# A change to a kernel

A Trainium2 kernel in Tile. Each change is traced through the code before it is run; then its result is given, and at the end why.

## The inputs

From the reference program:

~~~python
D_MODEL = 1024
BATCH = 1
SEQ = 1024
DEPTH = 1
N_MIXERS = 2
N_ATTN_LAYERS = (DEPTH + N_MIXERS - 1) // N_MIXERS
N_FOURIER_LAYERS = DEPTH // N_MIXERS
N_DIFF_HEADS = 8
DIFF_HEAD_DIM = D_MODEL // N_DIFF_HEADS // 2
DIFF_V_DIM = 2 * DIFF_HEAD_DIM
Q_BLOCK = 128
N_FOURIER_GROUPS = 4
FOURIER_GROUP_DIM = D_MODEL // N_FOURIER_GROUPS
N_EXPERT_GROUPS = 4
EXPERTS_PER_GROUP = 4
N_EXPERTS = N_EXPERT_GROUPS * EXPERTS_PER_GROUP
EXPERT_TOP_K = 2
D_EXPERT = D_MODEL // 2
N_ADA = 6
ADA_INIT_SCALE = 0.5
EPS = 1e-6
kernel_name = "hybrid_diffattn_fnet_hmoe_adaln"
_drawn_inputs = setup_inputs
def setup_inputs(seed: int = 0) -> dict:
    key = jax.random.key(seed)
    ks = jax.random.split(key, 24)
    D = D_MODEL
    def nrm(k, shape, scale):
        return jax.random.normal(k, shape, jnp.float32) * scale
    return {
        "x": nrm(ks[0], (BATCH, SEQ, D), 1.0),
        "c": nrm(ks[1], (BATCH, D), 1.0),
        "ada_w": nrm(ks[2], (DEPTH, D, N_ADA * D), ADA_INIT_SCALE * D ** -0.5),
        "ada_b": nrm(ks[3], (DEPTH, N_ADA * D), 0.02),
        "norm_mix": 1.0 + nrm(ks[4], (DEPTH, D), 0.02),
        "norm_ffn": 1.0 + nrm(ks[5], (DEPTH, D), 0.02),
        "attn_w_in": nrm(ks[6], (N_ATTN_LAYERS, D, 3 * D), D ** -0.5),
        "attn_lam_q1": nrm(ks[7], (N_ATTN_LAYERS, DIFF_HEAD_DIM), 0.1),
        "attn_lam_k1": nrm(ks[8], (N_ATTN_LAYERS, DIFF_HEAD_DIM), 0.1),
        "attn_lam_q2": nrm(ks[9], (N_ATTN_LAYERS, DIFF_HEAD_DIM), 0.1),
        "attn_lam_k2": nrm(ks[10], (N_ATTN_LAYERS, DIFF_HEAD_DIM), 0.1),
        "attn_subln": 1.0 + nrm(ks[11], (N_ATTN_LAYERS, DIFF_V_DIM), 0.02),
        "attn_w_out": nrm(ks[12], (N_ATTN_LAYERS, N_DIFF_HEADS * DIFF_V_DIM, D), (N_DIFF_HEADS * DIFF_V_DIM) ** -0.5),
        "fourier_w_in": nrm(ks[13], (N_FOURIER_LAYERS, D, D), D ** -0.5),
        "fourier_w_out": nrm(ks[14], (N_FOURIER_LAYERS, D, D), D ** -0.5),
        "router_group_w": nrm(ks[15], (DEPTH, D, N_EXPERT_GROUPS), D ** -0.5),
        "router_group_b": nrm(ks[16], (DEPTH, N_EXPERT_GROUPS), 0.01),
        "router_expert_w": nrm(ks[17], (DEPTH, D, N_EXPERT_GROUPS, EXPERTS_PER_GROUP), D ** -0.5),
        "router_expert_b": nrm(ks[18], (DEPTH, N_EXPERT_GROUPS, EXPERTS_PER_GROUP), 0.01),
        "expert_w_gate": nrm(ks[19], (DEPTH, N_EXPERTS, D, D_EXPERT), D ** -0.5),
        "expert_w_up": nrm(ks[20], (DEPTH, N_EXPERTS, D, D_EXPERT), D ** -0.5),
        "expert_w_down": nrm(ks[21], (DEPTH, N_EXPERTS, D_EXPERT, D), D_EXPERT ** -0.5),
        "norm_final": 1.0 + nrm(ks[22], (D,), 0.02),
    }
def setup_inputs(seed=0):
    import zlib
    import numpy as np
    out = dict(_drawn_inputs(seed))
    spreads = {}
    factors = {'norm_mix': 8.0,
     'norm_ffn': 5.288,
     'attn_lam_q1': 41.56,
     'attn_lam_k1': 60.744,
     'attn_lam_q2': 8.0,
     'attn_lam_k2': 8.0,
     'attn_subln': 7.882,
     'router_group_b': 8.0,
     'router_expert_b': 8.0,
     'norm_final': 8.038}
    for name, (base, spread) in spreads.items():
        noise = np.random.default_rng([zlib.crc32(name.encode()), seed]).standard_normal(out[name].shape)
        drawn = base * np.exp(spread * noise) if base else spread * noise
        out[name] = __import__('jax').numpy.asarray(drawn.astype(out[name].dtype))
    for name, factor in factors.items():
        out[name] = (out[name] * factor).astype(out[name].dtype)
    return out
~~~

## The kernel

This version passes the check below. Parts that the changes do not touch are left out, as marked.

~~~python
import concourse.bass as bass
import concourse.tile as tile
from concourse import mybir
F32 = mybir.dt.float32
F32R = mybir.dt.float32r
BF = mybir.dt.bfloat16
F16 = mybir.dt.float16
I32 = mybir.dt.int32
AF = mybir.ActivationFunctionType
OP = mybir.AluOpType
AX = mybir.AxisListType
PSUM = bass.MemoryType.PSUM
DRAM = bass.MemoryType.DRAM
P = 128
S = 1024
D = 1024
KT = D // P
TB = S // P
H = 8
DH = 64
G = 4
E = 4
NE = G * E
F = 512
EPS = 1e-6
LAM_INIT = 0.2
PAD_ROWS = P
def f(ap):
    return ap.bitcast(F32)
def build(tc, x, c, ada_w, ada_b, norm_mix, norm_ffn, w_in, lq1, lk1, lq2, lk2, subln, w_out,
# ... lines 31 to 37 left out
    def bcast(row):
        return row.to_broadcast([P, row.shape[-1]])
    const = tc.alloc_tile_pool(name="const", bufs=1)
    dram = tc.alloc_tile_pool(name="dram", bufs=1, space=DRAM)
    od = dram.tile([H, P, S], F32, name="od")
    h2d = dram.tile([S + PAD_ROWS, D], F32, name="h2d")
    accd = dram.tile([S + PAD_ROWS, D], F32, name="accd")
    modd = dram.tile([4, D], F32, name="modd")
# ... lines 46 to 48 left out
    ident = const.tile([P, P], F32, name="ident")
    epst = const.tile([P, 1], F32, name="epst")
    scol = const.tile([P, KT], F32, name="scol")
    shcol = const.tile([P, KT], F32, name="shcol")
    gcol = const.tile([P, 1], F32, name="gcol")
    nlam = const.tile([P, 1], F32, name="nlam")
    L = const.tile([P, TB, 20], F32, name="L")
    hpool = tc.alloc_tile_pool(name="hT", bufs=1)
    hH = hpool.tile([P, KT, S], F32R, name="hH", tag="hH")
    hL = hpool.tile([P, KT, S], F32R, name="hL", tag="hL")
    wpool = tc.alloc_tile_pool(name="w", bufs=2)
    WB = 2
    negd_pool = tc.alloc_tile_pool(name="negd", bufs=1)
    negd = negd_pool.tile([P, 1920], F16, name="negd")
    ones = negd_pool.tile([P, P], F32, name="ones")
    onesm = negd_pool.tile([P, P], F32, name="onesm")
    cols = negd_pool.tile([P, 40], F32, name="cols")
    ps = tc.alloc_tile_pool(name="ps", bufs=1, space=PSUM)
    st = tc.alloc_tile_pool(name="start", bufs=1)
    def ps_s():
        return ps.tile([P, S], F32, name="S", bufs=2)
    def ps_mm():
        return ps.tile([P, 512], F32, name="mm", bufs=2)
    def ps_tp():
        return ps.tile([P, 4, P], F32, name="tp")
    def ps_av():
        return ps.tile([P, 512], F32, name="av")
    LD = 16
    def ld_tile():
        return st.tile([P, D], F32, name="ld", bufs=LD)
    crow = st.tile([8, P], F32, name="crow")
    nc.sync.dma_start(crow, c.rearrange("b (k p) -> (b k) p", p=P))
    xb = []
    for t in range(TB):
        xt = ld_tile()
        nc.sync.dma_start(xt, x[t * P:(t + 1) * P])
        xb.append(xt)
    rows = st.tile([32, P], F32, name="rows")
    nc.scalar.dma_start(rows[0:8], norm_mix.rearrange("b (k p) -> (b k) p", p=P))
    nc.scalar.dma_start(rows[8:24], ada_b[:, 0:2 * D].rearrange("b (k p) -> (b k) p", p=P))
    nc.scalar.dma_start(rows[24:25], subln)
    NQ = 4
    QC = D // NQ
    KQ = KT // NQ
    adv = ada_w[:, 0:2 * D].rearrange("(k p) (j n) -> p k j n", p=P, j=2)
    aw = {}
    def load_aw(qt):
        for kh in range(0, KT, 2):
            a = ld_tile().rearrange("p (k j n) -> p k j n", k=2, j=2)
            for j in range(2):
                nc.sync.dma_start(a[:, :, j], adv[:, kh:kh + 2, j, qt * QC:(qt + 1) * QC])
            for i in range(2):
                aw[qt, kh + i] = a[:, i]
    Q, K, V = {}, {}, {}
    WS = {}
    def load_raw_w(h, m, raw=None):
        if raw is None:
            raw = wpool.tile([P, KT, P], F32, name="wraw", bufs=2)
        n0 = m * D + h * P
        nc.sync.dma_start(raw, w_in[:, :, n0:n0 + P])
        return raw
    def split_w(h, m, raw, pool=None, eng=nc.gpsimd):
        nb = 1 if pool else 2
        wh = (pool or wpool).tile([P, KT, P], F32R, name="wh", bufs=nb)
        wl = (pool or wpool).tile([P, KT, P], F32R, name="wl", bufs=nb)
        nc.scalar.copy(wh, raw)
        eng.tensor_tensor(wl, raw, f(wh), op=OP.subtract)
        WS[h, m] = (wh, wl)
    def load_split(h, m):
        split_w(h, m, load_raw_w(h, m))
# ... lines 119 to 121 left out
    idn = st.tile([P, P], F32, name="idn")
# ... lines 123 to 128 left out
    condc = const.tile([P, KT], F32, name="condc")
    cond = st.tile([P, KT], F32, name="cond")
# ... lines 131 to 134 left out
    xT = st.tile([P, KT, S], F32, name="xT")
    ss = st.tile([P, TB], F32, name="ss")
    rst = st.tile([P, TB], F32, name="rst")
    def square(t):
        nc.scalar.activation(ps_s(), xb[t], AF.Square, accum_out=ss[:, t:t + 1])
    def macc_step(qt, k):
        a = aw[qt, k]
        if k == 0:
            MA[qt] = st.tile([P, 2, QC], F32, name="macc", bufs=1)
            nc.vector.tensor_scalar(MA[qt], a, condc[:, 0:1], None, op0=OP.mult)
        else:
            nc.vector.scalar_tensor_tensor(MA[qt], a, condc[:, k:k + 1], MA[qt], op0=OP.mult, op1=OP.add)
    MA = {}
# ... lines 148 to 157 left out
    for t in range(TB):
# ... lines 159 to 164 left out
        for kk in range(2):
# ... lines 166 to 173 left out
            if t >= 6 and kk == 1:
                late.append((dst, pt))
            else:
                nc.vector.tensor_copy(dst, pt)
        if t == 3:
            pc = ps_av()
            nc.tensor.transpose(pc[:, 0:25], rows[0:25], ident[0:25, 0:25])
            nc.vector.tensor_copy(cols[:, 8:33], pc[:, 0:25])
    while late:
        nc.scalar.copy(*late.pop())
    for m in (1, 0):
# ... lines 185 to 188 left out
    def mod_quarter(qt):
# ... lines 190 to 207 left out
        for k in ks:
            eng = nc.gpsimd if k < 2 * KQ + 1 else nc.vector
            eng.tensor_tensor(hL[:, k], x2[k], f(hH[:, k]), op=OP.subtract)
    def chain_mm(pq, h, m, ch, k):
        wh, wl = WS[h, m]
        n = slice(ch * 512, (ch + 1) * 512)
        for i, (w, t) in enumerate(((wh, hH), (wh, hL), (wl, hH))):
            nc.tensor.matmul(pq, w[:, k], t[:, k, n], start=(k == 0 and i == 0), stop=(k == KT - 1 and i == 2))
            yield
    def quarter_chains(qt, ms, at=None):
        for k in range(qt * KQ, (qt + 1) * KQ):
            if at and k == qt * KQ + 1:
                at()
            for i in range(3):
                for m, ch in ms:
                    wh, wl = WS[0, m]
                    w, t = ((wh, hH), (wl, hH), (wh, hL))[i]
                    nc.tensor.matmul(chains[m, ch], w[:, k], t[:, k, ch * 512:(ch + 1) * 512],
                                     start=(k == 0 and i == 0), stop=(k == KT - 1 and i == 2))
# ... lines 227 to 233 left out
    for qt in range(NQ):
        if qt + 1 < NQ:
            quarter_chains(qt, order, lambda: mod_quarter(qt + 1))
        else:
            quarter_chains(qt, order[:3])
            quarter_chains(qt, order[3:])
    nc.vector.tensor_scalar(gcol, cols[:, 32:33], 1.0 - LAM_INIT, None, op0=OP.mult)
    lamv = st.tile([P, 4, DH], F32, name="lamv")
    for i, a in enumerate((lq1, lk1, lq2, lk2)):
        nc.sync.dma_start(lamv[:, i], bcast(a))
    lsum = st.tile([P, 2], F32, name="lsum")
    for i in range(2):
        lj = st.tile([P, DH], F32, name="lj")
# ... lines 247 to 251 left out
    zr = st.tile([P, 256], F32, name="zr")
# ... lines 253 to 257 left out
    at = tc.alloc_tile_pool(name="attn", bufs=1, reuse_waits="tile")
    at2 = tc.alloc_tile_pool(name="attn2", bufs=1, side="right", reuse_waits="tile")
    def evac_q(h, ch, pq):
        sc = DH ** -0.5 * 2.0 ** (h + 1)
        a = at.tile([P, 2, 512], F32R, name="Q", bufs=3)
        nc.scalar.activation(a[0:64, 0], pq[0:64], AF.Copy, scale=sc)
        nc.scalar.activation(a[64:128, 1], pq[64:128], AF.Copy, scale=sc)
        nc.vector.scalar_tensor_tensor(a[64:128, 0], pq[0:64], sc, f(a[0:64, 0]), op0=OP.mult, op1=OP.subtract)
        nc.vector.scalar_tensor_tensor(a[0:64, 1], pq[64:128], sc, f(a[64:128, 1]), op0=OP.mult, op1=OP.subtract)
        Q[h, ch] = a
    def evac_k(h, ch, pk):
        if ch == 0:
            K[h, 0] = at.tile([P, 3, S], F32R, name="K", bufs=2)
# ... lines 271 to 281 left out
    def evac_v(h, ch, pv):
        vt = at.tile([P, 512], F32, name="vt")
        nc.scalar.copy(vt, pv)
        return vt
    def finish_v(h, ch, vt):
        pt = ps_mm()
        for i in range(4):
            nc.tensor.transpose(pt[:, i * P:(i + 1) * P], vt[:, i * P:(i + 1) * P], ident)
            yield
        v = at.tile([P, 2, 512], F32R, name="V", bufs=4)
        nc.scalar.copy(v[:, 0], pt)
        nc.vector.tensor_tensor(v[:, 1], pt, f(v[:, 0]), op=OP.subtract)
        V[h, ch] = v
    def mm_gen(h, m, ch):
        pq = ps_mm()
        for k in range(KT):
            yield from chain_mm(pq, h, m, ch, k)
        return pq
# ... lines 300 to 325 left out
    def fill(n):
        while n > 0 and fill_q and fill_q[0][0] <= now[0]:
            try:
                next(fill_q[0][1])
                n -= 1
            except StopIteration:
                fill_q.pop(0)
    def until(d, key):
        while key not in d:
            fill(1)
    def qk(h, qb):
        ch, qo = divmod(qb, 4)
        until(K, (h, 1))
        until(Q, (h, ch))
# ... lines 340 to 354 left out
        for m in range(2):
            e = at2.tile([P, S], F32, name="E", bufs=4)
            mn = at2.tile([P, 1], F32, name="mn", bufs=4)
# ... lines 358 to 360 left out
            sm = at2.tile([P, 1], F32, name="sm", bufs=4)
            nc.scalar.activation(e, e, AF.Exp, bias=mn, scale=-1.0, accum_out=sm)
            r = at2.tile([P, 1], F32, name="r", bufs=4)
            nc.vector.reciprocal(r, sm)
            es.append(e)
            rs.append(r)
        r2 = at2.tile([P, 1], F32, name="r2", bufs=4)
        nc.scalar.activation(es[0], es[0], AF.Copy, scale=rs[0])
# ... lines 369 to 371 left out
    AT = {}
    def tr(h, qb, a, kk):
        if qb % 2 == 0 and kk == 0:
            AT[h, qb // 2] = (at2.tile([P, KT, 256], F32R, name="aH", bufs=2),
                              at2.tile([P, KT, 256], F32R, name="aL", bufs=2))
# ... lines 377 to 382 left out
        with tc.high_priority(offset=60):
            nc.scalar.copy(th[:, kk * 4:kk * 4 + 4, q], pt)
            nc.vector.tensor_tensor(tl[:, kk * 4:kk * 4 + 4, q], pt, f(th[:, kk * 4:kk * 4 + 4, q]), op=OP.subtract)
    def av(h, qp):
        until(V, (h, 0))
        until(V, (h, 1))
        th, tl = AT[h, qp]
        po = ps_av()
        o = po[:, 0:256]
        for k in range(KT):
            v = V[h, k // 4]
            vk = slice((k % 4) * P, (k % 4) * P + P)
            nc.tensor.matmul(o, v[:, 0, vk], th[:, k], start=(k == 0), stop=False)
            nc.tensor.matmul(o, v[:, 0, vk], tl[:, k], start=False, stop=False)
            nc.tensor.matmul(o, v[:, 1, vk], th[:, k], start=False, stop=(k == KT - 1))
        sq = at2.tile([P, 256], F32, name="sq", bufs=2)
        nc.scalar.activation(sq, o, AF.Square)
        return h, qp, po, sq
    def av_norm(h, qp, po, sq):
        o = po[:, 0:256]
        ms = po[:, 256:512]
        nc.tensor.matmul(ms, onesm, sq, start=True, stop=True)
        nc.scalar.activation(sq, ms, AF.Ln, bias=epst)
        nc.scalar.activation(sq, sq, AF.Exp, scale=-0.5)
        on = at2.tile([P, 256], F32, name="on", bufs=2)
        nc.vector.scalar_tensor_tensor(on, o, gcol, sq, op0=OP.mult, op1=OP.mult)
        nc.sync.dma_start(od[h, :, qp * 256:(qp + 1) * 256], on)
    def mod_gen():
        for j in range(8):
            c0 = 2 * D + j * 512
            acc = at2.tile([P, 512], F32, name="macc2")
            aws = []
            for k in range(KT):
                a = at2.tile([P, 512], F32, name="aw2", bufs=2)
# ... lines 417 to 422 left out
            bb = at2.tile([1, 512], F32, name="bb", tag="aw2", bufs=2)
# ... lines 424 to 428 left out
    A = {}
# ... lines 430 to 446 left out
    def post_consts():
        cst = at.tile([P, 3, D], F32, name="K", bufs=2)
        g1b, sh2b, s2b = (cst[:, i] for i in range(3))
        nfb = at.tile([P, D], F32, name="V", bufs=4)
        nc.sync.dma_start(g1b, bcast(modd[0:1]))
        nc.sync.dma_start(sh2b, bcast(modd[1:2]))
        nc.sync.dma_start(s2b, bcast(modd[2:3]))
        nc.sync.dma_start(nfb, bcast(norm_ffn))
        nc.vector.scalar_tensor_tensor(s2b, s2b, 1.0, nfb, op0=OP.add, op1=OP.mult)
        return g1b, sh2b, s2b
    def router_bias():
        srow = at2.tile([8, P], F32, name="srow", tag="on", bufs=2)
# ... lines 459 to 461 left out
        shc = at2.tile([P, KT], F32, name="shc", tag="sq", bufs=2)
        nc.vector.tensor_copy(shc, pt[:, 0:8])
        sw = at2.tile([P, KT, 20], F32, name="sw", tag="on", bufs=2)
# ... lines 465 to 469 left out
    WO = []
    def load_wo(h):
        if not WO:
            WO.append(hpool.tile([P, H, D], F32R, name="woH", tag="hH"))
            WO.append(hpool.tile([P, H, D], F32R, name="woL", tag="hL"))
        wr = wpool.tile([P, D], F32, name="wraw", bufs=2)
        nc.sync.dma_start(wr, w_out[:, h])
        nc.scalar.copy(WO[0][:, h], wr)
        nc.gpsimd.tensor_tensor(WO[1][:, h], wr, f(WO[0][:, h]), op=OP.subtract)
    def post_gen(cst):
        g1b, sh2b, s2b = cst
        st = {}
        def load(t):
            tk = slice(t * P, (t + 1) * P)
            orw = wpool.tile([P, H, P], F32, name="wraw", bufs=2)
            nc.sync.dma_start(orw, od.rearrange("h p t -> p h t")[:, :, tk])
            oH = wpool.tile([P, H, P], F32R, name="wh", bufs=2)
            oL = wpool.tile([P, H, P], F32R, name="wl", bufs=2)
            nc.scalar.copy(oH, orw)
            nc.vector.tensor_tensor(oL, orw, f(oH), op=OP.subtract)
            st[t] = [oH, oL]
        def chunk(t, n):
# ... lines 492 to 494 left out
            for h in range(H):
                for s, (w, wt) in enumerate(((oH, WO[0]), (oH, WO[1]), (oL, WO[0]))):
                    nc.tensor.matmul(py, w[:, h], wt[:, h, ns], start=(h == 0 and s == 0), stop=(h == H - 1 and s == 2))
                    yield
# ... lines 499 to 509 left out
        def trans(t, kk, pt=None):
            a = st[t][2]
            if kk == 0:
                st[t].append(at.tile([P, KT, P], F32, name="Q", bufs=3))
            h2T = st[t][6]
            if pt is None:
                pt = ps_tp() if kk == 0 else ps_av().rearrange("p (a b) -> p a b", b=P)
            for i in range(4):
                k = kk * 4 + i
                nc.tensor.transpose(pt[:, i], a[:, k * P:(k + 1) * P], ident)
                yield
            nc.scalar.copy(h2T[:, kk * 4:kk * 4 + 4], pt)
        def write_h2(t):
            a, rst = st[t][2], st[t][5]
            nc.vector.scalar_tensor_tensor(a, a, rst, sh2b, op0=OP.mult, op1=OP.add)
            nc.sync.dma_start(h2d[t * P:(t + 1) * P], a)
        def router(t, ks, pl):
            h2T = st[t][6]
            for k in ks:
                nc.tensor.matmul(pl, h2T[:, k], wr20[:, k], start=(k == 0), stop=(k == KT - 1))
                yield
            if k == KT - 1:
                nc.vector.scalar_tensor_tensor(L[:, t], pl, st[t][5], br20, op0=OP.mult, op1=OP.add)
        def pl_tp():
            return ps_tp().rearrange("p a b -> p (a b)")[:, 0:20]
        load(0)
        for t in range(TB):
            if t + 1 < TB:
                while now[0] < 7 * 8 + 2 * ((t + 1) // 2) + 4 and now[0] < 64:
                    yield
                load(t + 1)
            tg, nb = ("V", 4) if t % 2 else ("Q", 3)
            xt = at.tile([P, D], F32, name="xt", tag="V", bufs=4)
            nc.sync.dma_start(xt, x[t * P:(t + 1) * P])
            st[t] += [at.tile([P, D], F32, name="hrow", tag=tg, bufs=nb), xt,
                      const.tile([P, 2], F32, name="s2", bufs=2), const.tile([P, 1], F32, name="r2", bufs=2)]
# ... lines 546 to 576 left out
    wr20 = negd_pool.tile([P, KT, 20], F32, name="wr20")
    nc.sync.dma_start(wr20[:, :, 0:4], rgw[0].rearrange("(k p) g -> p k g", p=P))
    nc.sync.dma_start(wr20[:, :, 4:20], rew[0].rearrange("(k p) g e -> p k (g e)", p=P))
    br20 = negd_pool.tile([P, 20], F32, name="br20")
# ... lines 581 to 583 left out
    for h in range(1, H):
        fill_q.append(((h - 1) * 8 + (h > 1), gens.get(h) or qkv_gen(h)))
    mods = mod_gen()
    pend = None
    norm_pend = None
    for i, (h, qb) in enumerate(seq):
        now[0] = i
        if h == H - 1 and qb == 2:
            until(Q, (h, 1))
        if h == H - 1 and qb in (2, 3):
            for j in range(4):
                load_wo((qb - 2) * 4 + j)
            if qb == 3:
                cst = post_consts()
                fill_q.append((7 * 8 + 4, post_gen(cst)))
        if i + 1 < len(seq):
            A[seq[i + 1]] = qk(*seq[i + 1])
        fill(4)
# ... lines 602 to 610 left out
        tr(h, qb, A[h, qb], 1)
        fill(5)
        if i >= 2:
            for _ in range(2 if i % 4 == 0 else 1):
                next(mods, None)
        if qb % 2 == 1:
            pend = (h, qb // 2)
    WP = {}
    NP = 12
    NSLOT = 16
    HP = 100
    NRAW = 8
    NEARLY = 3
    PLO = (2, 3)
    CNT = 62
    XPH = (70, 84)
    SMM = 92
    NARM = 2
    GAT = 198
    M2 = 64
    PRV = (60, 72, 84, 100, 106, 200, 201, 201)
    PRV2 = (90, 96, 102, 200, 200, 201, 201, 201)
    FIN = (-1, 92, 201)
    SPL = (0, 0, 0, 0, 10, 20, 30, 40, 80, 90, 300, 300)
    RAW = {}
    def load_raw(e, i):
        raw = mwr.tile([P, 1024], F32, name="wraw", bufs=NRAW)
        if i < 8:
            src = (wg if i % 2 == 0 else wu)[0, e].rearrange("(k p) n -> p k n", p=P)
            hf, kk = i // 4, (i // 2) % 2
            nc.sync.dma_start(raw.rearrange("p (k n) -> p k n", k=4),
                              src[:, kk * 4:kk * 4 + 4, hf * 256:hf * 256 + 256])
        else:
            nc.sync.dma_start(raw, wd[0, e, (i - 8) * P:(i - 7) * P])
        RAW[e, i] = raw
    nslot = [0]
    def slot_tiles():
        pool, nb = (mwr, NEARLY) if nslot[0] % NSLOT < NEARLY else (mw, NSLOT - NEARLY)
        nslot[0] += 1
        return [pool.tile([P, 1024], F32R, name=n, bufs=nb) for n in ("whi", "wlo")]
    def split_hi(e, i):
        if (e, i) not in WP:
            WP[e, i] = slot_tiles()
        nc.scalar.copy(WP[e, i][0], RAW[e, i])
    def split_lo(e, i, eng=None):
        high, low = WP[e, i]
        eng = eng or (nc.gpsimd if i in ((6, 7) if e == NE - 1 else PLO) else nc.vector)
        eng.tensor_tensor(low, RAW[e, i], f(high), op=OP.subtract)
    def split_piece(e, i):
        split_hi(e, i)
        split_lo(e, i)
    nraw, nsplit = [0], [0]
    def raw_to(n):
        while nraw[0] < min(n, NE * NP):
            load_raw(*divmod(nraw[0], NP))
            nraw[0] += 1
    def split_to(n, done=0):
        while nsplit[0] < min(n, NE * NP):
            if done == 0:
                split_piece(*divmod(nsplit[0], NP))
            nsplit[0] += 1
            raw_to(nsplit[0] + NRAW)
    now[0] = 64
    fill(6)
    norm_pend = av(*pend)
    fill(12)
    av_norm(*norm_pend)
    at2.release()
    mwr = tc.alloc_tile_pool(name="moewr", bufs=1, side="right", reuse_waits="tile")
    raw_to(NRAW)
    for i in range(NEARLY):
        split_hi(0, i)
        split_lo(0, i, nc.gpsimd)
    nsplit[0] = NEARLY
    raw_to(NRAW + NEARLY)
    fill(1 << 30)
    at.release()
    ps.release()
    negd_pool.release()
    wpool.release()
    hpool.release()
    mp = tc.alloc_tile_pool(name="moe", bufs=1, reuse_waits="tile")
    mps = tc.alloc_tile_pool(name="moep", bufs=1, space=PSUM, reuse_waits="tile")
    mw = tc.alloc_tile_pool(name="moew", bufs=1, reuse_waits="tile")
    iop = mp.tile([P, P], F32, name="iop", tag="xa")
    nc.gpsimd.iota(iop, pattern=[[1, P]], base=0, channel_multiplier=-1, allow_small_or_imprecise_dtypes=True)
    scr2 = mp.tile([P, D], F32, name="scr2", tag="xb")
    ut = scr2[:, 256:320].bitcast(BF)
# ... lines 699 to 701 left out
    io1 = mp.tile([P, P + M2], BF, name="io1")
    nc.gpsimd.iota(io1, pattern=[[1, P + M2]], base=1, channel_multiplier=0, allow_small_or_imprecise_dtypes=True)
    pri = mp.tile([P, 4], F32, name="pri")
    nc.gpsimd.iota(pri, pattern=[[-1, 4]], base=4, channel_multiplier=0, allow_small_or_imprecise_dtypes=True)
    pj = mp.tile([P, 1], F32, name="pj")
    nc.gpsimd.iota(pj, pattern=[[0, 1]], base=S, channel_multiplier=1, allow_small_or_imprecise_dtypes=True)
    njn = mp.tile([P, 1], F32, name="njn")
    nc.gpsimd.iota(njn, pattern=[[0, 1]], base=0, channel_multiplier=-1, allow_small_or_imprecise_dtypes=True)
    g2b = mp.tile([P, D], F32, name="g2b")
    nc.scalar.dma_start(g2b, bcast(modd[3:4]))
    mhalf = mp.tile([P, 1], F32, name="mhalf")
    nc.gpsimd.memset(mhalf, -0.5)
    v = nc.vector
    scr = mp.tile([P, D], F32, name="scr", tag="yo")
    used = [0]
    def rtile(n, *shape, dt=F32):
# ... lines 718 to 724 left out
        if dt != F32:
            a = a.bitcast(dt)
        if len(shape) == 1:
            return a
        names = ["d%d" % i for i in range(len(shape))]
        return a.rearrange("p (%s) -> p %s" % (" ".join(names), " ".join(names)),
                           **{k: d for k, d in zip(names[1:], shape[1:])})
    prib = pri[:, None, :].to_broadcast([P, TB, 4])
    def first_max(name, src, mx):
        v.tensor_reduce(mx, src, axis=AX.X, op=OP.max)
        o = rtile(name, TB, 4)
        wm = rtile(name + "w", TB)
        v.tensor_tensor(o, src, mx[:, :, None].to_broadcast([P, TB, 4]), op=OP.is_equal)
        yield o
        v.tensor_tensor(o, o, prib, op=OP.mult)
        v.tensor_reduce(wm, o, axis=AX.X, op=OP.max)
        yield
        v.tensor_tensor(o, o, wm[:, :, None].to_broadcast([P, TB, 4]), op=OP.is_equal)
        yield
    aux = mp.tile([P, TB, NE, 6], BF, name="aux")
    ti = scr2[:, 0:P].rearrange("p (t e) -> p t e", t=TB)
    nc.gpsimd.iota(ti, pattern=[[0, TB], [0, NE]], base=0, channel_multiplier=1,
                   allow_small_or_imprecise_dtypes=True)
    nc.gpsimd.tensor_copy(aux[:, :, :, 0], ti)
    ti2 = scr2[:, P:2 * P].rearrange("p (t e) -> p t e", t=TB)
    nc.gpsimd.iota(ti2, pattern=[[P, TB], [0, NE]], base=-S, channel_multiplier=0,
                   allow_small_or_imprecise_dtypes=True)
    nc.gpsimd.tensor_copy(aux[:, :, :, 1], ti2)
# ... lines 753 to 790 left out
    v.tensor_scalar(w1, d2, 1.0, None, op0=OP.add)
    mkb = rtile("mkb", TB, NE, dt=BF)
    v.tensor_tensor(mkb.rearrange("p t (g e) -> p t g e", g=G), oGb, t4[:, :, None, :].to_broadcast([P, TB, G, E]),
                    op=OP.mult)
    ppos = mps.tile([P, TB, NE], F32, name="idx")
    nc.tensor.matmul(ppos, ut, mkb, start=True, stop=False)
    for t in range(TB - 1):
        nc.tensor.matmul(ppos[:, t + 1:], ob, mkb[:, t:t + 1].to_broadcast([P, TB - 1 - t, NE]),
                         start=False, stop=(t == TB - 2))
    v.reciprocal(w1, w1)
    v.tensor_tensor(w1, w1, gw, op=OP.mult)
    v.tensor_tensor(d2, d2, w1, op=OP.mult)
    pos1 = mp.tile([P, TB, NE], F32, name="pos1")
    v.scalar_tensor_tensor(pos1, ppos, 1.0, mkb, op0=OP.add, op1=OP.mult)
    pcnt = mps.tile([P, NE], F32, name="idx")
    for t in range(TB):
        nc.tensor.matmul(pcnt, ob, mkb[:, t], start=(t == 0), stop=(t == TB - 1))
    cnt = mp.tile([P, NE], I32, name="cnt")
    gates = rtile("gates", TB, G, E)
    gr = gates.rearrange("p t g e -> p t (g e)")
    def gate_parts():
        ew = rtile("ew", TB, E)
        v.tensor_tensor(ew, o1, w1[:, :, None].to_broadcast([P, TB, E]), op=OP.mult)
        v.tensor_tensor(t4, o2, d2[:, :, None].to_broadcast([P, TB, E]), op=OP.mult)
        v.tensor_tensor(ew, ew, t4, op=OP.add)
        v.tensor_tensor(gates, oGb, ew[:, :, None, :].to_broadcast([P, TB, G, E]), op=OP.mult)
        for i in range(3):
            v.tensor_copy(aux[:, :, :, 3 + i], gr)
            if i < 2:
                v.tensor_tensor(gr, gr, aux[:, :, :, 3 + i], op=OP.subtract)
    def slots(e, nb, base=None, eng=nc.gpsimd):
        n = P + M2 if nb == 2 else P
        if base is None:
            oh = mp.tile([P, TB, n], BF, name="oh")
        else:
            oh = mp.tile([P, TB, n], BF, name="ohl", tag="hs")
        if base is None:
            for t in range(TB):
                eng.tensor_scalar(oh[:, t, :n], io1[:, :n], pos1[:, t, e:e + 1], None, op0=OP.is_equal)
        else:
            for t in range(TB):
                v.tensor_scalar(oh[:, t, :n], io1[:, :n], base, pos1[:, t, e:e + 1], op0=OP.add, op1=OP.is_equal)
        return oh
    def slots_mm(e, nb, oh):
        g = nc.gpsimd
        pi = mps.tile([P, 2, 6], F32, name="idx")
        for b in range(nb):
            m = M2 if b else P
            for t in range(TB):
                nc.tensor.matmul(pi[:m, b], oh[:, t, b * P:b * P + m], aux[:, t, e], start=(t == 0), stop=(t == TB - 1))
        ax = mp.tile([P, 2, 6], F32, name="ax", bufs=2)
        if nb == 2:
            g.memset(ax[M2:, 1], 0.0)
            nc.scalar.copy(ax[:M2, 1], pi[:M2, 1])
        nc.scalar.copy(ax[:, 0], pi[:, 0])
        tt = mp.tile([P, 2, 4], F32, name="tt", bufs=4)
        idx = mp.tile([P, 2], I32, name="ix", bufs=4)
        g.tensor_scalar(tt[:, :nb, 0], ax[:, :nb, 2], njn, pj, op0=OP.mult, op1=OP.add)
        g.tensor_tensor(tt[:, :nb, 1], ax[:, :nb, 0], ax[:, :nb, 1], op=OP.add)
        g.tensor_tensor(tt[:, :nb, 2], tt[:, :nb, 0], tt[:, :nb, 1], op=OP.add)
        g.tensor_copy(idx[:, :nb], tt[:, :nb, 2])
        g.tensor_tensor(tt[:, :nb, 2], ax[:, :nb, 3], ax[:, :nb, 4], op=OP.add)
        g.tensor_tensor(tt[:, :nb, 3], tt[:, :nb, 2], ax[:, :nb, 5], op=OP.add)
        return idx, tt
    def gather(idx, b, tag, xg=None):
        if xg is None:
            xg = mp.tile([P, D], F32, name="xg" + tag, tag=tag)
        m = M2 if b else P
        nc.gpsimd.indirect_dma_start(out=xg[:m], out_offset=None, in_=h2d,
                                     in_offset=bass.IndirectOffsetOnAxis(ap=idx[:m, b:b + 1], axis=0))
        return xg
    def xpose(xg, XT=None):
        if XT is None:
            XT = mp.tile([P, 2, KT, P], F32R, name="XT", bufs=2)
        for kk in range(2):
            pt = mps.tile([P, 4, P], F32, name="xt", bufs=2)
            for i in range(4):
                k = kk * 4 + i
                nc.tensor.transpose(pt[:, i], xg[:, k * P:(k + 1) * P], ident)
                yield
            r = slice(kk * 4, kk * 4 + 4)
            with tc.high_priority(offset=HP):
                nc.scalar.copy(XT[:, 0, r], pt)
                v.tensor_tensor(XT[:, 1, r], pt, f(XT[:, 0, r]), op=OP.subtract)
        return XT
    def small_pe(xg):
        pt = mps.tile([P, KT, M2], F32, name="xt", bufs=2)
        for k in range(KT):
            nc.tensor.transpose(pt[:, k], xg[:M2, k * P:(k + 1) * P], ident[:M2, :M2])
        return pt
    def small_evac(pt, XT):
        for k in range(0, KT, 4):
            nc.scalar.copy(XT[:, 0, k:k + 4, 0:M2], pt[:, k:k + 4])
            v.tensor_tensor(XT[:, 0, k:k + 4, M2:], pt[:, k:k + 4], f(XT[:, 0, k:k + 4, 0:M2]), op=OP.subtract)
    def run(g):
        try:
            while True:
                next(g)
        except StopIteration as r:
            return r.value
    PB = []
    nfin, yo14, ix14, ss14, jk = [None], [None], [None], [None], [None]
    def acc_rows(ix, xc):
        nc.gpsimd.indirect_dma_start(out=xc, out_offset=None, in_=accd,
                                     in_offset=bass.IndirectOffsetOnAxis(ap=ix, axis=0))
        return xc
    def out_rows(ix, o):
        nc.gpsimd.indirect_dma_start(out=out, out_offset=bass.IndirectOffsetOnAxis(ap=ix, axis=0),
                                     in_=o, in_offset=None, bounds_check=S - 1, oob_is_err=False)
    def rstd_of(ss, R=P):
        nc.gpsimd.tensor_scalar(ss[:, 0:1], ss[:, 0:1], 1.0 / D, EPS, op0=OP.mult, op1=OP.add)
        nc.gpsimd.tensor_tensor(ss[:, 1:2], ss[:, 0:1], mhalf[:R], op=OP.pow)
        return ss[:, 1:2]
    def ss_tile():
        return mp.tile([P, 2], F32, name="ss", bufs=8)
    def finish14(step=None):
        xc, yo = PB[3], yo14[0]
        if step in (0, None):
            nc.gpsimd.tensor_tensor(xc, xc, yo, op=OP.add)
        if step in (1, None):
            ss14[0] = ss_tile()
            nc.scalar.activation(yo, xc, AF.Square, accum_out=ss14[0][:, 0:1])
            rstd_of(ss14[0])
        if step in (2, None):
            v.scalar_tensor_tensor(xc, xc, ss14[0][:, 1:2], nfin[0], op0=OP.mult, op1=OP.mult)
            out_rows(ix14[0], xc)
# ... lines 917 to 932 left out
    def norm_load(t, p):
        nc.sync.dma_start(p, accd[t * P:(t + 1) * P])
    def norm_sum(t, p):
        SS[t] = ss_tile()
        nc.scalar.activation(jk[0], p, AF.Square, accum_out=SS[t][:, 0:1])
        rstd_of(SS[t])
    def norm_store(t, p):
        v.scalar_tensor_tensor(p, p, SS[t][:, 1:2], nfin[0], op0=OP.mult, op1=OP.mult)
        nc.sync.dma_start(out[t * P:(t + 1) * P], p)
    SS = {}
    TERMS = {P: ((0, 0), (0, 1), (1, 0)), M2: ((0, 0), (0, 1))}
    def gu(e, XT, hf, R, tag="gu"):
        pg = mps.tile([P, 2, 256], F32, name="gu", tag=tag, bufs=2 if tag == "gu" else 1)
        for k in range(KT):
            for xi, wi in TERMS[R]:
                for i in range(2):
                    yield
                    w = WP[e, hf * 4 + (k // 4) * 2 + i][wi].rearrange("p (k n) -> p k n", k=4)
                    nc.tensor.matmul(pg[:, i], XT[:, xi, k], w[:, k % 4], start=(k == 0 and xi == 0 and wi == 0 and i == 0),
                                     stop=(k == KT - 1 and (xi, wi) == TERMS[R][-1] and i == 1), skip_group_check=True)
        return pg
    def gate(pg, g, R, lo=None):
        sl = mp.tile([P, 256], F32, name="sl")
        if R == M2:
            lo = lo[:R].rearrange("p (i n) -> p i n", i=2)
            nc.scalar.copy(lo, pg[R:])
            v.tensor_tensor(lo, lo, pg[:R], op=OP.add)
            pg = lo
        nc.scalar.activation(sl[:R], pg[:R, 0], AF.Silu)
        v.scalar_tensor_tensor(sl[:R], sl[:R], g[:R], pg[:R, 1], op0=OP.mult, op1=OP.mult)
        return sl
    def hid(sl, R, name="hid", bufs=2):
        ph = mps.tile([P, 2, P], F32, name="tp")
        for i in range(2):
            nc.tensor.transpose(ph[:, i, :R], sl[:R, i * P:(i + 1) * P], ident[:R, :R])
        hT = mp.tile([P, 2, 2, P], F32R, name=name, bufs=bufs)
        hi, lo = (hT[:, 0, :, :R], hT[:, 0, :, R:]) if R == M2 else (hT[:, 0], hT[:, 1])
        nc.scalar.copy(hi, ph[:, :, :R])
        v.tensor_tensor(lo, ph[:, :, :R], f(hi), op=OP.subtract)
        return hT
    def down(e, py, hf, hT, R, ns=(0, 1)):
        terms = [(i, xi, wi) for i in range(2) for xi, wi in TERMS[R]]
        terms.sort(key=lambda t: t[1])
        for n in ns:
            for j, (i, xi, wi) in enumerate(terms):
                yield
                nc.tensor.matmul(py[n], hT[:, xi, i], WP[e, 8 + hf * 2 + i][wi][:, n * 512:(n + 1) * 512],
                                 start=(hf == 0 and j == 0), stop=(hf == 1 and j == len(terms) - 1), skip_group_check=True)
    def take(g, n):
        for _ in range(n):
            next(g, None)
    def fold(py, yo, n):
        r = slice(n * 512, (n + 1) * 512)
        nc.scalar.copy(yo[:M2, r], py[n][M2:])
        v.tensor_tensor(yo[:M2, r], yo[:M2, r], py[n][:M2], op=OP.add)
    def scatter_add(ix, yo):
        nc.gpsimd.indirect_dma_start(out=accd, out_offset=bass.IndirectOffsetOnAxis(ap=ix, axis=0),
                                     in_=yo, in_offset=None, compute_op=OP.add)
    def over_tiles(e):
        if e == NE - 2:
            return PB[0], PB[1]
        if e == NE - 1:
            return [mwr.tile([P, D], F32, name="wraw", bufs=NRAW) for _ in range(2)]
        return None, mp.tile([P, D], F32, name="yo")
    def over_finish(e, ix, R, xc, yo):
        if e < NE - 1:
            scatter_add(ix[:R], yo[:R])
        if e >= NE - 2:
            xc, yo = xc[:R], yo[:R]
            v.tensor_tensor(xc, xc, yo, op=OP.add)
            sq = ss_tile()[:R]
            nc.scalar.activation(yo, xc, AF.Square, accum_out=sq[:, 0:1])
            r = rstd_of(sq, R)
            v.scalar_tensor_tensor(xc, xc, r, nfin[0][:R], op0=OP.mult, op1=OP.mult)
            out_rows(ix[:R], xc)
    def over_block(e, XT, ix, g, R, lo=None):
        xc, yo = over_tiles(e)
        if xc is not None:
            acc_rows(ix[:R], xc[:R])
        py = [mps.tile([P, 512], F32, name="py%d" % n, tag="xt", bufs=2) for n in range(2)]
# ... lines 1013 to 1023 left out
    def over_loop(e, XT, n):
        tc.no_sync_barrier()
        with tc.If(n > P + M2):
            v.memset(bs, float(P + M2))
            with tc.For_i(P + M2, n, P):
                ix, tx = slots_mm(e, 1, slots(e, 1, base=bs))
                xl = XG[e, 1]
                gather(ix, 0, None, xl)
                over_block(e, run(xpose(xl, XT)), ix[:, 0:1], tx[:, 0, 3:4], P)
                v.tensor_scalar(bs, bs, float(P), None, op0=OP.add)
    def block(e, XT, idx, tt, hooks):
        count = [0]
        ix = idx[:, 0:1]
        xc = []
        last = e == NE - 1
        if e >= NE - 2:
            hooks = hooks + [(62, lambda: xc.append(acc_rows(ix, PB[3] if not last else mp.tile([P, D], F32, name="xc", tag="xa"))))]
        hooks = sorted(hooks, key=lambda hk: hk[0])
        py = [mps.tile([P, 512], F32, name="py%d" % i) for i in range(2)]
        def upto(c):
            while hooks and hooks[0][0] <= c:
                hooks.pop(0)[1]()
        def go(g, n=1 << 30):
            try:
                for _ in range(n):
                    next(g)
                    upto(count[0])
                    count[0] += 1
            except StopIteration as r:
                return r.value
        s0 = gate(go(gu(e, XT, 0, P)), tt[:, 0, 3:4], P)
        g1 = gu(e, XT, 1, P)
        go(g1, 20)
        h0 = hid(s0, P)
        pg1 = go(g1)
        if last:
            s1 = gate(pg1, tt[:, 0, 3:4], P)
            go(down(e, py, 0, h0, P))
            h1 = hid(s1, P)
            nc.scalar.preload_act_table_set("natural_log_exp_and_others")
            upto(1 << 30)
            run(down(e, py, 1, h1, P))
            finish15(ix, py, mp.tile([P, D], F32, name="yo"), xc[0])
        else:
            upto(199)
        n = cnts[e]
        nx = [divmod(j, NP) for j in range(nsplit[0], nsplit[0] + (0 if last else NARM))]
        for j in nx:
            WP[j] = slot_tiles()
        def splits():
            for j in nx:
                split_hi(*j)
                split_lo(*j)
        tc.no_sync_barrier()
        with tc.If(n > P) as arm:
            pt = small_pe(XG[e, 1])
            g = tt[:, 1, 3:4]
            xs = XG[e, 1]
            if last:
                small_evac(pt, XT)
                over_block(e, XT, idx[:, 1:2], g, M2, xs)
            else:
                oxc, oyo = over_tiles(e)
                if oxc is not None:
                    acc_rows(idx[:M2, 1:2], oxc[:M2])
                s1 = gate(pg1, tt[:, 0, 3:4], P)
# ... lines 1090 to 1094 left out
                spy = [mps.tile([P, 512], F32, name="spy%d" % n, tag="xt", bufs=2) for n in range(2)]
# ... lines 1096 to 1111 left out
                nc.gpsimd.tensor_tensor(oyo[:M2], oyo[:M2], g2b[:M2], op=OP.mult)
                over_finish(e, idx[:, 1:2], M2, oxc, oyo)
            over_loop(e, XT, n)
        if last:
            return
        with arm.Else():
            s1 = gate(pg1, tt[:, 0, 3:4], P)
            d = down(e, py, 0, h0, P)
            take(d, 7)
            h1 = hid(s1, P)
            splits()
            run(d)
            run(down(e, py, 1, h1, P))
        split_to(nsplit[0] + NARM, done=NARM)
        if e < NE - 2:
            for j in range(nsplit[0], nsplit[0] + 2):
                split_hi(*divmod(j, NP))
        yo = yo14[0] if e == NE - 2 else mp.tile([P, D], F32, name="yo")
        v.tensor_tensor(yo[:, 0:512], py[0], g2b[:, 0:512], op=OP.mult)
        nc.scalar.copy(yo[:, 512:1024], py[1])
        if e < NE - 2:
            for j in range(nsplit[0], nsplit[0] + 2):
                split_lo(*divmod(j, NP))
            split_to(nsplit[0] + 2, done=2)
        nc.gpsimd.tensor_tensor(yo[:, 512:1024], yo[:, 512:1024], g2b[:, 512:1024], op=OP.mult)
        scatter_add(ix, yo)
        if e == NE - 2:
            nc.gpsimd.tensor_copy(ix14[0], ix)
        upto(1 << 30)
    oh = slots(0, 2, eng=v)
    v.tensor_copy(cnt, pcnt)
    gate_parts()
    ns = {0: slots_mm(0, 2, oh)}
    XG = {(0, 0): gather(ns[0][0], 0, "xa"), (0, 1): gather(ns[0][0], 1, "xb")}
    oh = slots(1, 2, eng=v)
    for i in range(NEARLY, NRAW):
        split_hi(0, i)
    for i in range(NEARLY, NRAW):
        split_lo(0, i)
    nsplit[0] = NRAW
    raw_to(2 * NRAW)
    XT = run(xpose(XG[0, 0]))
    ns[1] = slots_mm(1, 2, oh)
    XG[1, 0] = gather(ns[1][0], 0, "xa")
    split_to(NP)
    bs = mp.tile([P, 1], F32, name="bs")
    cnts = {}
    for e in range(NE):
        idx, tt = ns[e]
        def load_cnt(e=e):
            cnts[e] = nc.values_load(cnt[0:1, e:e + 1], min_val=0, max_val=S)
        hooks = [(CNT, load_cnt)]
        if e + 1 < NE:
            xp = [None]
            def xpose_half(e=e, xp=xp):
                if xp[0] is None:
                    xp[0] = xpose(XG[e + 1, 0])
                    for _ in range(4):
                        next(xp[0])
                else:
                    xp[0] = run(xp[0])
            hooks += [(XPH[0], xpose_half), (XPH[1], xpose_half)]
        if e + 2 < NE:
            oh = slots(e + 2, 2)
            def smm(e=e, oh=oh):
                ns[e + 2] = slots_mm(e + 2, 2, oh)
            def gat(e=e):
                XG[e + 2, 0] = gather(ns[e + 2][0], 0, "xa")
            hooks += [(SMM, smm), (GAT, gat)]
        s0 = nsplit[0]
        for j in range(NP if e == NE - 1 else 8):
            n = NP * e + NSLOT - NP + j + 1
            hooks.append((SPL[j], lambda n=n: split_to(n)))
        if e == NE - 2:
            nfin[0] = mp.tile([P, D], F32, name="nfin", tag="oh")
            nc.sync.dma_start(nfin[0], bcast(norm_final.rearrange("(b n) -> b n", b=1)))
            yo14[0] = jk[0] = mp.tile([P, D], F32, name="yo14", tag="yo")
            ix14[0] = mp.tile([P, 1], I32, name="ix14")
            def loads():
                PB.extend(f(a) for _ in range(2) for a in slot_tiles())
                for t in range(3):
                    norm_load(t, PB[t])
            hooks.append((51, loads))
            for t in range(3):
                hooks.append((PRV[t], lambda t=t: norm_sum(t, PB[t])))
                hooks.append((PRV[t], lambda t=t: norm_store(t, PB[t])))
        if e == NE - 1:
            def loads():
                for t in range(3):
                    norm_load(3 + t, PB[t])
                for t in range(2):
                    PB.append(mwr.tile([P, D], F32, name="wraw", bufs=NRAW))
                    norm_load(6 + t, PB[4 + t])
                jk[0] = mwr.tile([P, D], F32, name="wraw", bufs=NRAW)
            hooks.append((48, loads))
            for i in range(3):
                hooks.append((FIN[i], lambda i=i: finish14(i)))
            for t in range(3, TB):
                hooks.append((PRV[t], lambda t=t: norm_sum(t, PB[t - 3 if t < 6 else t - 2])))
                hooks.append((PRV2[t], lambda t=t: norm_store(t, PB[t - 3 if t < 6 else t - 2])))
        block(e, XT, idx, tt, hooks)
        if e + 1 < NE:
            XG[e + 1, 1] = gather(ns[e + 1][0], 1, "xb")
            XT = xp[0]
# ... lines 1216 to 1223 left out
_INS = ["x", "c", "ada_w", "ada_b", "norm_mix", "norm_ffn", "attn_w_in", "attn_lam_q1", "attn_lam_k1",
        "attn_lam_q2", "attn_lam_k2", "attn_subln", "attn_w_out", "router_group_w", "router_group_b",
        "router_expert_w", "router_expert_b", "expert_w_gate", "expert_w_up", "expert_w_down", "norm_final"]
def kernel(**inputs):
# ... lines 1228 to 1232 left out
    for name in _INS:
        a = np.ascontiguousarray(inputs[name])
        arrays["in_" + name] = a
        args.append(nc.dram_tensor("in_" + name, a.shape, mybir.dt.from_np(a.dtype), kind="ExternalInput").ap())
    o = nc.dram_tensor("out_0", (1, S, D), F32, kind="ExternalOutput").ap()
# ... lines 1238 to 1242 left out
~~~

## The check

Each version is built for the chip and then run in the instruction-level simulator with its race detector on. The run must end, and the outputs must be finite and agree with the reference within bounds. A version can fail by a data race, a semaphore race, a deadlock, NaN or inf, wrong values, a read of memory that it has not written, or a refusal by the build. The simulator fills memory that was never written with NaN and refuses most reads of bytes that still belong to an earlier tile. Tile gives a tile its slot at its first write; tiles of one tag take their slots in the order in which the code first writes them, while other ready work may be reordered; a deadlock over slots is found when the kernel is built. The race detector takes semaphore waits and drains, with what follows from them, as order. Queue order serves between TensorE's matmuls and transposes, except in the row-tile case below; on another engine it does not order a compute instruction's write after an earlier compute instruction's read, whatever the distance. It also counts as data races, when nothing orders them, two engines on one PSUM bank and 32-partition quadrant, reads included; two matmuls from different row tiles of one tiling mode into one bank and quadrant; and two Pool instructions in which different Q7 cores both read or both write the same 16 partitions, the cores being counted from each operand's start partition. A wait on an engine's compute instruction covers its earlier compute instructions. Most reads of SBUF or PSUM bytes last written under another tensor's name are refused, padding included.

## Change 1, to the kernel above

~~~diff
--- before.py
+++ after.py
@@ -621,9 +621,8 @@
     HP = 100
     NRAW = 8
     NEARLY = 3
-    PLO = (2, 3)
     CNT = 62
-    XPH = (70, 84)
+    XPH = (74, 86)
     SMM = 92
     NARM = 2
     GAT = 198
@@ -631,7 +630,6 @@
     PRV = (60, 72, 84, 100, 106, 200, 201, 201)
     PRV2 = (90, 96, 102, 200, 200, 201, 201, 201)
     FIN = (-1, 92, 201)
-    SPL = (0, 0, 0, 0, 10, 20, 30, 40, 80, 90, 300, 300)
     RAW = {}
     def load_raw(e, i):
         raw = mwr.tile([P, 1024], F32, name="wraw", bufs=NRAW)
@@ -648,28 +646,37 @@
         pool, nb = (mwr, NEARLY) if nslot[0] % NSLOT < NEARLY else (mw, NSLOT - NEARLY)
         nslot[0] += 1
         return [pool.tile([P, 1024], F32R, name=n, bufs=nb) for n in ("whi", "wlo")]
+    def slots_to(n):
+        while nheld[0] < n:
+            WP[divmod(nheld[0], NP)] = slot_tiles()
+            nheld[0] += 1
     def split_hi(e, i):
-        if (e, i) not in WP:
-            WP[e, i] = slot_tiles()
+        slots_to(e * NP + i + 1)
         nc.scalar.copy(WP[e, i][0], RAW[e, i])
     def split_lo(e, i, eng=None):
         high, low = WP[e, i]
-        eng = eng or (nc.gpsimd if i in ((6, 7) if e == NE - 1 else PLO) else nc.vector)
+        eng = eng or (nc.gpsimd if i in PLO else nc.vector)
         eng.tensor_tensor(low, RAW[e, i], f(high), op=OP.subtract)
     def split_piece(e, i):
         split_hi(e, i)
         split_lo(e, i)
-    nraw, nsplit = [0], [0]
+    nraw, nsplit, nheld = [0], [0], [0]
+    PLO = (3, 10)
+    SPL = [(0, split_hi, 4), (0, split_lo, 4), (0, split_hi, 5), (0, split_lo, 5), (2, split_hi, 6), (3, split_hi, 7),
+           (30, split_lo, 6), (50, split_hi, 10), (51, split_lo, 10), (52, split_lo, 7), (54, split_hi, 11), (69, split_hi, 8),
+           (69, split_lo, 8), (72, split_hi, 9), (76, split_lo, 9), (80, split_lo, 11)]
+    SPL15 = (0, 0, 0, 0, 0, 0, 40, 50, 60, 70)
     def raw_to(n):
         while nraw[0] < min(n, NE * NP):
             load_raw(*divmod(nraw[0], NP))
             nraw[0] += 1
-    def split_to(n, done=0):
+    def split_to(n):
         while nsplit[0] < min(n, NE * NP):
-            if done == 0:
-                split_piece(*divmod(nsplit[0], NP))
-            nsplit[0] += 1
-            raw_to(nsplit[0] + NRAW)
+            split_piece(*divmod(nsplit[0], NP))
+            split_done(1)
+    def split_done(n):
+        nsplit[0] += n
+        raw_to(nsplit[0] + NRAW)
     now[0] = 64
     fill(6)
     norm_pend = av(*pend)
@@ -681,8 +688,7 @@
     for i in range(NEARLY):
         split_hi(0, i)
         split_lo(0, i, nc.gpsimd)
-    nsplit[0] = NEARLY
-    raw_to(NRAW + NEARLY)
+    split_done(NEARLY)
     fill(1 << 30)
     at.release()
     ps.release()
@@ -1068,8 +1074,7 @@
             upto(199)
         n = cnts[e]
         nx = [divmod(j, NP) for j in range(nsplit[0], nsplit[0] + (0 if last else NARM))]
-        for j in nx:
-            WP[j] = slot_tiles()
+        slots_to(nsplit[0] + len(nx))
         def splits():
             for j in nx:
                 split_hi(*j)
@@ -1122,17 +1127,16 @@
             splits()
             run(d)
             run(down(e, py, 1, h1, P))
-        split_to(nsplit[0] + NARM, done=NARM)
-        if e < NE - 2:
-            for j in range(nsplit[0], nsplit[0] + 2):
-                split_hi(*divmod(j, NP))
+        split_done(NARM)
+        nx = [divmod(j, NP) for j in range(nsplit[0], nsplit[0] + (2 if e < NE - 2 else 0))]
+        for j in nx:
+            split_hi(*j)
         yo = yo14[0] if e == NE - 2 else mp.tile([P, D], F32, name="yo")
         v.tensor_tensor(yo[:, 0:512], py[0], g2b[:, 0:512], op=OP.mult)
         nc.scalar.copy(yo[:, 512:1024], py[1])
-        if e < NE - 2:
-            for j in range(nsplit[0], nsplit[0] + 2):
-                split_lo(*divmod(j, NP))
-            split_to(nsplit[0] + 2, done=2)
+        for j in nx:
+            split_lo(*j)
+        split_done(len(nx))
         nc.gpsimd.tensor_tensor(yo[:, 512:1024], yo[:, 512:1024], g2b[:, 512:1024], op=OP.mult)
         scatter_add(ix, yo)
         if e == NE - 2:
@@ -1148,8 +1152,7 @@
         split_hi(0, i)
     for i in range(NEARLY, NRAW):
         split_lo(0, i)
-    nsplit[0] = NRAW
-    raw_to(2 * NRAW)
+    split_done(NRAW - NEARLY)
     XT = run(xpose(XG[0, 0]))
     ns[1] = slots_mm(1, 2, oh)
     XG[1, 0] = gather(ns[1][0], 0, "xa")
@@ -1178,10 +1181,13 @@
             def gat(e=e):
                 XG[e + 2, 0] = gather(ns[e + 2][0], 0, "xa")
             hooks += [(SMM, smm), (GAT, gat)]
-        s0 = nsplit[0]
-        for j in range(NP if e == NE - 1 else 8):
-            n = NP * e + NSLOT - NP + j + 1
-            hooks.append((SPL[j], lambda n=n: split_to(n)))
+        if 0 < e < NE - 1:
+            for c, what, i in SPL:
+                hooks.append((c, lambda e=e, i=i, what=what: what(e, i)))
+            hooks.append((SPL[-1][0], lambda: split_done(8)))
+        elif e:
+            for j, c in enumerate(SPL15):
+                hooks.append((c, lambda n=NP * e + 3 + j: split_to(n)))
         if e == NE - 2:
             nfin[0] = mp.tile([P, D], F32, name="nfin", tag="oh")
             nc.sync.dma_start(nfin[0], bcast(norm_final.rearrange("(b n) -> b n", b=1)))
~~~

### Trace

**Step 1, the diff in order.**
- `PLO` and `SPL` leave the constants; `XPH` becomes (74, 86).
- `slots_to(n)` hands out `slot_tiles()` in index order, counted by `nheld`. `split_hi` calls it. This touches tags "whi"/"wlo" in `mwr` (3 slots) and `mw` (13).
- `PLO = (3, 10)`: the low half of those pieces goes to Pool, for every expert.
- The new `SPL` lists separate high and low halves out of index order (10 and 11 before 8 and 9). `SPL15` serves the last expert.
- `split_to` loses `done`; `split_done(n)` advances `nsplit` and loads raws ("wraw", 8 slots).
- Startup, arm and after-arm code use `split_done` and `slots_to`.
- The hook list is by expert: none for e=0, `SPL` for 1 to 14, `SPL15` for 15.

**Step 2, startup names and counters.** Is any name used before it exists? `slots_to` reads `nheld`, `split_lo` reads `PLO`, and `split_to` reads `split_done`; all are bound before the first call, `raw_to(NRAW)` and the loop over `NEARLY`. Pieces 0, 1, 2 give nslot 0, 1, 2, all in `mwr`, so `mw` is not needed until piece 3, after its pool is made. `split_done(3)` gives nsplit 3 and raws to 11. Pieces 3 to 7 follow, and `split_done(5)` gives 8 and raws to 16, equal to the old `2 * NRAW`. `split_to(NP)` reaches 12 with raws to 20.

**Step 3, counters across blocks.** Block 0 has no split hooks; the old ones asked for n = 5 to 12 and did nothing at nsplit 12. `slots_to(14)` holds (1,0) and (1,1). `split_done(2)` gives 14, and two more pieces give 16 = 12·1+4. Block 1 splits eight pieces and `split_done(8)` gives 24; the arm and the tail give 28 = 12·2+4. Block 13 leaves 172 = 12·14+4. Block 14 goes to 180, then 182, with an empty second `nx`. Block 15 asks for 183 to 192, ten pieces, as `SPL15` has ten entries. The counts agree.

**Step 4, does every matmul find its halves written?** A `gu` of R = P yields 8·3·2 = 48 times, each before its matmul. Half 0 spans counts 0 to 47, half 1 spans 48 to 95. Half 1 with k < 4 reads pieces 4 and 5 from count 48; both are complete at count 0. From count 72 it reads 6 and 7: highs at 2 and 3, lows at 30 and 52. `go(g1, 20)` stops after count 67, and `hid` reads no weights. Pieces 8 to 11 are read by `down`, after `upto(199)`; their last half is at 80. Within one count the stable `sorted` keeps `(69, split_hi, 8)` ahead of `(69, split_lo, 8)`, and `split_done(8)` behind `(80, split_lo, 11)`. No half is read unwritten.

**Step 5, the last expert.** Pieces 0 and 1 come from the arm in block 14. The hook at count 0 runs after the first yield, before the first matmul, and splits 2 to 7. Pieces 8 to 11 come at 40, 50, 60, 70; `down` begins after count 95. `slots_to(192)` in `block` is then a no-op, since `nheld` is already 192.

**Step 6, raw availability and slots.** At the start of block e, nsplit is 12e+4, so raws reach 12e+12: pieces 4 to 11 fill the eight "wraw" slots exactly. The next eight loads wait until count 80, when every reader of those slots has been traced. So no load waits for a split written after it. The arm pieces (e+1,0) and (e+1,1) are in the raws up to 12e+20, loaded before the `tc.If`.

**Step 7, "wraw" in block 15.** At count 48 two tiles are written by `norm_load(6 + t, ...)`, while splits 9, 10 and 11 are now still to come. After count 0 nsplit is 188, so all raws to 191 are loaded. Live are 184 to 191; by 48 the splits of 184 to 188 are traced, leaving five slots to be freed. Two are taken at 48. `jk` is first written at `PRV[3]` = 100, past the last split at 70. `over_tiles` takes two more. No cycle appears.

**Step 8, weight slots out of order.** Can writing 10 before 8 and 9 use up slots? `split_hi(e, 10)` makes `slots_to` create 8, 9 and 10 in order, so pool membership (nslot % 16 < 3) is unchanged; only first writes permute. In blocks 0 to 13, sixteen consecutive pieces contain 13 of `mw` and 3 of `mwr`, and pieces 12e to 12e+15 are all that lives in these slots while block e runs. Pieces 4 to 11 therefore take slots of expert e−1, whose matmuls are all traced earlier. The permutation stays inside one expert, so the tile 13 first writes back also belongs to an earlier expert. "whi" and "wlo" having different orders changes nothing in this.

**Step 9, PB in block 14.** `loads` at 51 now runs before piece 11 gets its slot at 54. Pieces to 178 have nslot 0 to 178, PB gets 179 and 180, piece 179 gets 181. Modulo 16 these are 3, 4 and 5: all `mw`, as before. In `mw` then: pieces 168 to 175, 179, two PB, and 180 and 181 (nslot 182 and 183): 8+1+2+2 = 13. It fits, and the nine slots taken during block 14 come from expert 13's nine `mw` tiles (156 to 159, 163 to 167). Block 15 needs nslot 184 to 191 in `mw`: 8+2+2 = 12; and 192, 193 in `mwr`, freed by expert 14.

**Step 10, engines and ordering.** Pool's new operands are SBUF only: `RAW`, `f(high)` and `low`, at 128 partitions from 0. The Trainium skill's GPSIMD page says consecutive Pool instructions are no barrier between cores, but each core here works on its own 16 partitions, and Tile supplies the semaphores for the tile dependencies. No hand-written wait was removed.

**Step 11, transposes.** `xpose_half` at 74 takes an "xt" bank and does four transposes; at 86 it resumes, evacuates and finishes. Both run before 92 (`smm`) and before the arm, which uses "xt" again. `XG[e + 1, 0]` was gathered at 198 of the preceding block or at startup.

**Step 12, closures.** `splits` reads `nx`, rebound only after both arms are traced. Hook lambdas bind e, i and `what` as defaults; `split_done(8)` needs none. Lines 1096 to 1111 of the If arm are left out and presumably call `splits`; nothing rests on a guess about them.

**Step 13, forecast.** Nothing found fails. The arithmetic of each split is the same, only engine and time move. The riskiest new access is piece 11's tiles in block 14 after PB's; the count of 13 against `NSLOT - NEARLY` closes it. The version should pass.

Verdict before the run: it passes the check (chance of passing: 88 in 100).

### Result

The version passed the check.

## Why change 1 passed

A near version deadlocked:

~~~text
DeadlockException: Deadlock detected!
Tile wraw_7487 (needed by I-7488, InstDMACopy from kernel.py::639) is waiting for a slot of tag 'wraw' (without tag= or offset=, a tile's tag is its name) of pool 'moewr' (bufs=8); all of that tag's slots are held by wraw_7320, wraw_7326, wraw_7332, wraw_7338, wraw_7479, wraw_7481, wraw_7483, wraw_7485.
If the tiles on a line above must be live at the same time, raise bufs= for their tag or give some of them another tag.
  line 1244, in kernel: with tile.TileContext(nc) as tc:
~~~

From that version to this one:

~~~diff
--- before.py
+++ after.py
@@ -1182,9 +1182,9 @@
                 XG[e + 2, 0] = gather(ns[e + 2][0], 0, "xa")
             hooks += [(SMM, smm), (GAT, gat)]
-        if e < NE - 1:
+        if 0 < e < NE - 1:
             for c, what, i in SPL:
                 hooks.append((c, lambda e=e, i=i, what=what: what(e, i)))
             hooks.append((SPL[-1][0], lambda: split_done(8)))
-        else:
+        elif e:
             for j, c in enumerate(SPL15):
                 hooks.append((c, lambda n=NP * e + 3 + j: split_to(n)))
~~~

The weak place is block 0. Startup already splits expert 0: `split_to(NP)` leaves nsplit at 12 and raws 0 to 19 requested. A block that runs the `SPL` hooks must begin with eight unsplit pieces of its own; block 0 has none. `if 0 < e < NE - 1:` keeps it out, so nsplit goes 12, 14, 16, which is the 12e+4 that block 1 needs.

The near version's `if e < NE - 1:` let block 0 in. `split_done(8)` at count 80 then moved nsplit from 12 to 20 with no piece of expert 1 split, and asked for raws 20 to 27. Raws 12 to 15 had no reader left, so they kept no slots, and 20 to 23 found slots beside 16 to 19. Raws 16 to 19 are read only by block 1's hooks, and raws 20 to 23 are read there too; those hooks are traced after block 0's `tc.If`.

The message fits: eight "wraw" slots are held, four with ids six apart (likely 16 to 19, one load per split piece) and four two apart (likely 20 to 23, bare loads). `wraw_7487`, likely raw 24, has no slot. The message does not name the pieces. The rule is the message's: a tile waits for a slot of its tag, and the build refuses a cycle. No program was made, so nothing reached a chip.

The trace in hindsight. Step 3 decided it, with step 6: block 0 has no split hooks, and each hooked block starts with exactly eight raws to split. Step 6 is too wide in "At the start of block e, nsplit is 12e+4": that holds for blocks 1 to 14, while block 0 starts at 12 and block 15 at 182 (not 184). Its slot conclusion stands for the hooked blocks, and step 7 counts block 15 separately. The counts of step 3 recount correctly, and so do the 13 "mw" tiles of step 9.

Step 12 guesses that the left-out If lines "presumably call `splits`", and its "nothing rests on a guess about them" is false: steps 4 and 5 need the arm pieces split there, while the counters of step 3 move by `split_done` alone. The pass settles the slot-order doubts of steps 7 to 9.

To carry over. When a counter-driven prefetch schedule becomes a fixed list of hooks, run the first and last blocks by hand: a hook that advances the counter unconditionally must not run where its pieces were already done. Check that every buffer slot requested by that advance has its last reader traced before the request.
